# A change to a kernel

A Trainium2 kernel in Tile. Each change is traced through the code before it is run; then its result is given, and at the end why.

## The inputs

From the reference program:

~~~python
D_MODEL = 1024
BATCH = 1
SEQ = 256
DEPTH = 2
CTX_LEN = 256
GRID_W = 64
MIX_WIDTH = D_MODEL
ATTN_HEAD_DIM = 64
ATTN_HEADS = MIX_WIDTH // (2 * ATTN_HEAD_DIM)
ATTN_KV_HEADS = ATTN_HEADS // 4
ATTN_GROUP = ATTN_HEADS // ATTN_KV_HEADS
ATTN_WIDTH = ATTN_HEADS * ATTN_HEAD_DIM
KV_WIDTH = ATTN_KV_HEADS * ATTN_HEAD_DIM
WINDOW = 128
BLOCK = 128
ROPE_BASE = 10000.0
RET_HEADS = 4
RET_WIDTH = MIX_WIDTH - ATTN_WIDTH
RET_V_DIM = RET_WIDTH // RET_HEADS
RET_QK_DIM = RET_V_DIM // 2
RET_QK_WIDTH = RET_HEADS * RET_QK_DIM
CHUNK = 128
IN_WIDTH = ATTN_WIDTH + 2 * KV_WIDTH + 2 * RET_QK_WIDTH + 2 * RET_WIDTH
D_FF = 256 * ((8 * D_MODEL // 3 + 255) // 256)
FFN_RESIDUAL = 0.5
N_MOD = 9
RMS_EPS = 1e-6
GN_EPS = 1e-5
NEG_INF = -1e30
kernel_name = 'hybrid_swa_retention_macaron_dit'
_drawn_inputs = setup_inputs
def setup_inputs(seed: int = 0) -> dict:
    key = jax.random.key(seed)
    ks = jax.random.split(key, 18)
    nrm = jax.random.normal
    f32 = jnp.float32
    base_logit = jnp.log(2.0 ** (5.0 + jnp.arange(RET_HEADS, dtype=f32)) - 1.0)
    return {
        'x': nrm(ks[0], (BATCH, SEQ, D_MODEL), f32),
        'c': nrm(ks[1], (BATCH, D_MODEL), f32),
        'ctx': nrm(ks[2], (BATCH, CTX_LEN, D_MODEL), f32),
        'c_ctx': nrm(ks[3], (D_MODEL,), f32),
        'ada_w': nrm(ks[4], (DEPTH, D_MODEL, N_MOD * D_MODEL), f32) * (0.5 * D_MODEL ** -0.5),
        'ada_b': nrm(ks[5], (DEPTH, N_MOD * D_MODEL), f32) * 0.01,
        'norm_pre': 1.0 + 0.05 * nrm(ks[6], (DEPTH, 3, D_MODEL), f32),
        'norm_post': 1.0 + 0.05 * nrm(ks[7], (DEPTH, 3, D_MODEL), f32),
        'ffn1_wi': nrm(ks[8], (DEPTH, D_MODEL, 2 * D_FF), f32) * D_MODEL ** -0.5,
        'ffn1_wo': nrm(ks[9], (DEPTH, D_FF, D_MODEL), f32) * D_FF ** -0.5,
        'ffn2_wi': nrm(ks[10], (DEPTH, D_MODEL, 2 * D_FF), f32) * D_MODEL ** -0.5,
        'ffn2_wo': nrm(ks[11], (DEPTH, D_FF, D_MODEL), f32) * D_FF ** -0.5,
        'w_in': nrm(ks[12], (DEPTH, D_MODEL, IN_WIDTH), f32) * D_MODEL ** -0.5,
        'w_out': nrm(ks[13], (DEPTH, MIX_WIDTH, D_MODEL), f32) * MIX_WIDTH ** -0.5,
        'attn_sink': 0.5 * nrm(ks[14], (DEPTH, ATTN_HEADS), f32),
        'ret_decay_fwd': base_logit + 0.05 * nrm(ks[15], (DEPTH, RET_HEADS), f32),
        'ret_decay_bwd': base_logit + 0.05 * nrm(ks[16], (DEPTH, RET_HEADS), f32),
        'ret_gn': 1.0 + 0.05 * nrm(ks[17], (DEPTH, RET_WIDTH), f32),
    }
def setup_inputs(seed=0):
    import zlib
    import numpy as np
    out = dict(_drawn_inputs(seed))
    spreads = {}
    factors = {}
    for name, (base, spread) in spreads.items():
        noise = np.random.default_rng([zlib.crc32(name.encode()), seed]).standard_normal(out[name].shape)
        drawn = base * np.exp(spread * noise) if base else spread * noise
        out[name] = jnp.asarray(drawn.astype(out[name].dtype))
    for name, factor in factors.items():
        out[name] = (out[name] * factor).astype(out[name].dtype)
    return out
~~~

## The kernel

This version passes the check below.

~~~python
from contextlib import ExitStack
import concourse.bass as bass
import concourse.tile as tile
from concourse import mybir
from concourse._compat import with_exitstack
from concourse.masks import make_identity
F32 = mybir.dt.float32
R = mybir.dt.float32r
AF = mybir.ActivationFunctionType
ALU = mybir.AluOpType
AX = mybir.AxisListType
P = 128
L = 2
D = 1024
KT = 8
NFF = 22
TOK = 512
LAT = 256
NMOD = 9
RMS_EPS = 1e-6
GN_EPS = 1e-5
NEG = -1e30
@with_exitstack
def hybrid_kernel(ctx: ExitStack, tc: tile.TileContext, A: dict, out: bass.AP):
    nc = tc.nc
    pool = lambda name, bufs, **kw: ctx.enter_context(tc.tile_pool(name=name, bufs=bufs, **kw))
    const = pool("const", 1)
    wp = pool("w", 1)
    act = pool("act", 1)
    t2 = pool("t2", 1)
    ps_p = pool("ps", 8, space=bass.MemoryType.PSUM)
    dram = pool("dram", 1, space=bass.MemoryType.DRAM)
    def psum(shape, name="ps"):
        return ps_p.tile(shape, F32, tag="ps", name=name)
    def t2k(shape, dt=F32, name="t"):
        return t2.tile(shape, dt, tag="t2k", name=name, bufs=24)
    def t4k(shape, dt=F32, name="u"):
        return t2.tile(shape, dt, tag="t4k", name=name, bufs=6)
    def small(shape, name, bufs=4):
        return t2.tile(shape, F32, tag=name, name=name, bufs=bufs)
    ident = const.tile([P, P], F32, name="ident")
    make_identity(nc, ident)
    identr = const.tile([P, P], R, name="identr")
    nc.vector.tensor_copy(identr, ident)
    mhalf = const.tile([P, 4], F32, name="mhalf")
    nc.vector.memset(mhalf, -0.5)
    perm = const.tile([P, 2, P], F32, name="perm")
    trir = const.tile([P, 2, P], R, name="trir")
    gpre = const.tile([P, L, 3, KT], F32, name="gpre")
    rope = const.tile([P, 4, 256], F32, name="rope")
    edge = const.tile([P, 384], F32, name="edge")
    negsink = const.tile([P, L, 8], F32, name="negsink")
    sink = const.tile([P, L, 8], F32, name="sink")
    lg = const.tile([P, L, 2, 4], F32, name="lg")
    lgk = const.tile([P, 4, L, 2, 4], F32, name="lgk")
    shT = const.tile([P, 3, KT, 2], F32, name="shT")
    scT = const.tile([P, 3, KT, 2], F32, name="scT")
    ctile = const.tile([P, KT, 32], F32, name="ctile")
    vz = [const.tile([P, 2, 320], R, name=f"vz{t}") for t in range(4)]
    for v in vz:
        nc.gpsimd.memset(v.bitcast(F32), 0.0)
    h = act.tile([P, 4, D], F32, name="h")
    c_in = small([P, KT, 2], "c_in", 1)
    nc.sync.dma_start(c_in, A["cT"])
    nc.vector.memset(ctile, 0.0)
    nc.scalar.activation(ctile[:, :, 0:2], c_in, AF.Silu)
    for t in range(4):
        nc.gpsimd.dma_start(h[:, t, :], A["tok"][t])
    nc.gpsimd.dma_start(gpre, A["gpre"])
    nc.gpsimd.dma_start(perm, A["perm"])
    tri = t2k([P, 2, P], name="tri")
    nc.gpsimd.dma_start(tri, A["tri"])
    nc.gpsimd.dma_start(sink, A["sink"])
    nc.gpsimd.dma_start(rope, A["rope"])
    nc.gpsimd.dma_start(edge, A["edge"])
    nc.vector.tensor_copy(trir, tri)
    nc.vector.tensor_scalar_mul(negsink, sink, -1.0)
    dec = small([P, 16], "dec", 1)
    nc.gpsimd.dma_start(dec, A["decay"])
    eb = small([P, 16], "eb", 1)
    nc.vector.memset(eb, 2.718281828459045)
    na = small([P, 16], "na", 1)
    nc.vector.tensor_scalar_mul(na, dec, -1.0)
    nc.vector.tensor_tensor(out=na, in0=na, in1=dec, op=ALU.min)
    z = small([P, 16], "z", 1)
    nc.gpsimd.tensor_tensor(out=z, in0=eb, in1=na, op=ALU.pow)
    w = small([P, 16], "wz", 1)
    nc.vector.tensor_scalar_add(w, z, 2.0)
    nc.vector.reciprocal(w, w)
    nc.vector.tensor_mul(w, w, z)
    w2 = small([P, 16], "w2", 1)
    nc.vector.tensor_mul(w2, w, w)
    acc = small([P, 16], "accz", 1)
    nc.vector.tensor_scalar(out=acc, in0=w2, scalar1=1.0 / 19, scalar2=1.0 / 17, op0=ALU.mult, op1=ALU.add)
    for n in (15, 13, 11, 9, 7, 5, 3, 1):
        nc.vector.tensor_mul(acc, acc, w2)
        nc.vector.tensor_scalar_add(acc, acc, 1.0 / n)
    nc.vector.tensor_mul(acc, acc, w)
    nc.vector.tensor_scalar_mul(acc, acc, 2.0)
    nc.vector.tensor_scalar_min(dec, dec, 0.0)
    lgf = lg.rearrange("p l d h -> p (l d h)")
    nc.vector.tensor_sub(lgf, dec, acc)
    for n, v in enumerate((-1.0, 128.0, 256.0, 384.0)):
        nc.vector.tensor_scalar_mul(lgk[:, n].rearrange("p l d h -> p (l d h)"), lgf, v)
    def load_raw(src, shape):
        raw = wp.tile([P, 1024], F32, tag="raw", name="raw", bufs=5)
        n = shape[0] * shape[1]
        nc.sync.dma_start(raw[:, :n], src)
        return raw[:, :n].rearrange("p (a b) -> p a b", a=shape[0])
    def load_w(src, shape):
        raw = load_raw(src, shape)
        hi = wp.tile([P, shape[0], shape[1]], R, tag="whi", name="whi", bufs=3)
        lo = wp.tile([P, shape[0], shape[1]], R, tag="wlo", name="wlo", bufs=3)
        nc.scalar.activation(hi, raw, AF.Copy)
        nc.vector.tensor_sub(lo, raw, hi.bitcast(F32))
        return hi, lo
    def mm3(ps, shi, slo, mhi, mlo, first, last):
        nc.tensor.matmul(ps, lhsT=shi, rhs=mhi, start=first, stop=False)
        nc.tensor.matmul(ps, lhsT=shi, rhs=mlo, start=False, stop=False)
        nc.tensor.matmul(ps, lhsT=slo, rhs=mhi, start=False, stop=last)
    gdram = {}
    def ada_steps(l, m):
        ps = psum([P, 256], "ps_ada")
        for k in range(KT):
            wr = load_raw(A["ada_w"][l, m, k], (1, D))
            for j in range(4):
                nc.tensor.matmul(ps[32 * j:32 * j + 32, :], lhsT=ctile[:, k, :],
                                 rhs=wr[:, 0, 256 * j:256 * j + 256], start=(k == 0), stop=(k == KT - 1))
            yield
        ab = small([P, 256], "ab", 1)
        nc.gpsimd.dma_start(ab, A["ada_b"][l, m])
        mod = small([P, 256], "mod", 1)
        nc.vector.tensor_add(mod, ps, ab)
        sub, kind = divmod(m, 3)
        if kind == 2:
            gp = small([P, 256], "ab", 1)
            nc.gpsimd.dma_start(gp, A["gpost"][l, sub])
            nc.vector.scalar_tensor_tensor(out=mod, in0=mod, scalar=(1.0 if sub == 1 else 0.5), in1=gp,
                                           op0=ALU.mult, op1=ALU.mult)
            gd = dram.tile([P, 256], F32, name=f"gd{l}{m}", tag=f"gd{l}{m}")
            nc.gpsimd.dma_start(gd, mod)
            gdram[l, sub] = gd
        else:
            pt = psum([P, 2, P], "ps_mt")
            for c2 in range(2):
                nc.tensor.transpose(pt[:, c2, :], mod[:, 128 * c2:128 * c2 + 128], ident)
            dst = shT if kind == 0 else scT
            for s in range(2):
                v = pt.rearrange("p c (j r) -> p j c r", r=32)[:, :, :, s]
                o = dst[:, sub, :, s].rearrange("p (j c) -> p j c", c=2)
                if kind == 0:
                    nc.vector.tensor_copy(o, v)
                else:
                    g = gpre[:, l, sub, :].rearrange("p (j c) -> p j c", c=2)
                    nc.vector.scalar_tensor_tensor(out=o, in0=v, scalar=1.0, in1=g, op0=ALU.add, op1=ALU.mult)
        yield
    class Filler:
        def __init__(self):
            self.todo = []
        def add(self, l, ms):
            self.todo += [ada_steps(l, m) for m in ms]
        def step(self, n=1):
            while self.todo and n > 0:
                try:
                    next(self.todo[0])
                    n -= 1
                except StopIteration:
                    self.todo.pop(0)
        def drain(self):
            self.step(10 ** 6)
    ada = Filler()
    def gate_tiles(l, sub, streams):
        gt = act.tile([P, 2, 4, 256], F32, tag="gm", name="gate")
        rows = gdram[l, sub].rearrange("(j r) c -> r j c", r=32)
        for s in range(streams):
            nc.sync.dma_start(gt[:, s], rows[s:s + 1].to_broadcast([P, 4, 256]))
        return [gt[:, s].rearrange("p j c -> p (j c)") for s in range(streams)]
    xns = {}
    def rsqrt(v):
        r = small([P, 1], "rstd", 12)
        nc.gpsimd.tensor_tensor(out=r, in0=v, in1=mhalf[:, 0:1], op=ALU.pow)
        return r
    def pre_scale(t):
        x = t4k([P, D], name="xn")
        ss = small([P, 1], "ss", 12)
        nc.scalar.activation(x, h[:, t, :], AF.Square, scale=D ** -0.5, accum_out=ss)
        nc.vector.tensor_scalar_add(ss, ss, RMS_EPS)
        nc.vector.tensor_scalar_mul(x, h[:, t, :], rsqrt(ss))
        xns[t] = x
    def pre_norm(sub, streams):
        uhi = act.tile([P, KT, TOK], R, tag="uhi", name="uhi")
        ulo = act.tile([P, KT, TOK], R, tag="ulo", name="ulo")
        for s in range(streams):
            xn = [xns.pop(2 * s), xns.pop(2 * s + 1)]
            for k2 in range(0, KT, 2):
                pt = psum([P, 2, 256], "ps_tr")
                for k in (0, 1):
                    for i in (0, 1):
                        nc.tensor.transpose(pt[:, k, 128 * i:128 * i + 128],
                                            xn[i][:, 128 * (k2 + k):128 * (k2 + k) + 128], ident)
                uf = t2k([P, 2, 256], name="uf")
                cols = slice(256 * s, 256 * s + 256)
                for k in (0, 1):
                    sc, sh = scT[:, sub, k2 + k, s:s + 1], shT[:, sub, k2 + k, s:s + 1]
                    nc.scalar.activation(uf[:, k, :], pt[:, k, :], AF.Identity, scale=sc, bias=sh)
                nc.vector.tensor_copy(uhi[:, k2:k2 + 2, cols], uf)
                nc.vector.tensor_sub(ulo[:, k2:k2 + 2, cols], uf, uhi[:, k2:k2 + 2, cols].bitcast(F32))
        return uhi, ulo
    def post_half(y, gates, t, half):
        junk = small([P, 512], "junk", 1)
        ss = small([P, 1], "ssy", 12)
        nc.scalar.activation(junk, y, AF.Square, scale=D ** -0.5, accum_out=ss)
        x = t2k([P, 512], name="x")
        nc.vector.tensor_mul(x, y, gates[t // 2][:, 512 * half:512 * half + 512])
        return ss, x
    def post_norm(parts, t, then):
        st = small([P, 1], "ssum", 12)
        nc.vector.scalar_tensor_tensor(out=st, in0=parts[0][0], scalar=RMS_EPS, in1=parts[1][0],
                                       op0=ALU.add, op1=ALU.add)
        r = rsqrt(st)
        for i in (0, 1):
            hh = h[:, t, 512 * i:512 * i + 512]
            nc.vector.scalar_tensor_tensor(out=hh, in0=parts[i][1], scalar=r, in1=hh, op0=ALU.mult, op1=ALU.add)
            if then == "out":
                nc.sync.dma_start(out[128 * t:128 * t + 128, 512 * i:512 * i + 512], hh)
    def finish(parts, t, nt, then):
        post_norm(parts, t, then)
        if then != "out":
            if t:
                pre_scale(t - 1)
            if t == nt - 1:
                pre_scale(t)
    def ffn(l, name, sub, streams, nfill, then):
        n = LAT * streams
        nt = n // P
        uhi, ulo = pre_norm(sub, streams)
        wi, wo = A[name + "_wi"], A[name + "_wo"]
        g = []
        for f in range(NFF):
            w4 = [load_w(wi[l, 2 * f + ab], (KT, P)) for ab in range(2)]
            gf = t2k([P, n], name="g")
            spans = [(LAT * s, LAT * s + LAT) for s in range(streams)] if f == 0 else [(0, n)]
            for c0, c1 in spans:
                ps = [psum([P, c1 - c0], "ps_up") for _ in range(2)]
                order = [(k, ab) for k in range(KT) for ab in range(2)] if f == 0 else \
                        [(k, ab) for ab in range(2) for k in range(KT)]
                for k, ab in order:
                    hi, lo = w4[ab]
                    mm3(ps[ab], hi[:, k, :], lo[:, k, :], uhi[:, k, c0:c1], ulo[:, k, c0:c1], k == 0, k == KT - 1)
                nc.scalar.activation(gf[:, c0:c1], ps[0], AF.Silu)
                nc.vector.tensor_mul(gf[:, c0:c1], gf[:, c0:c1], ps[1])
            g.append(gf)
            ada.step(nfill * (f + 1) // NFF - nfill * f // NFF)
        gates = gate_tiles(l, sub, streams)
        parts = [[None, None] for _ in range(nt)]
        for half in range(2):
            ys = [psum([P, 512], "ps_dn") for _ in range(nt)]
            def prep(c):
                hi, lo = load_w(wo[l, half, :, 1024 * c:1024 * c + 1024], (2, 512))
                ghi = t4k([P, 2, n], R, name="ghi")
                glo = t4k([P, 2, n], R, name="glo")
                for i in (0, 1):
                    nc.scalar.activation(ghi[:, i, :], g[2 * c + i], AF.Copy)
                    nc.vector.tensor_sub(glo[:, i, :], g[2 * c + i], ghi[:, i, :].bitcast(F32))
                return hi, lo, ghi, glo
            def mm(c, w4, t):
                hi, lo, ghi, glo = w4
                for i in (0, 1):
                    f = 2 * c + i
                    cs = slice(128 * t, 128 * t + 128)
                    nc.tensor.matmul(ys[t], lhsT=ghi[:, i, cs], rhs=hi[:, i, :], start=(f == 0), stop=False)
                    nc.tensor.matmul(ys[t], lhsT=glo[:, i, cs], rhs=hi[:, i, :], start=False, stop=False)
                    nc.tensor.matmul(ys[t], lhsT=ghi[:, i, cs], rhs=lo[:, i, :], start=False, stop=(f == NFF - 1))
            n_c = NFF // 2
            for c in range(n_c - 2):
                w4 = prep(c)
                for t in range(nt):
                    mm(c, w4, t)
            tail = [(c, prep(c)) for c in (n_c - 2, n_c - 1)]
            for t in range(nt):
                for c, w4 in tail:
                    mm(c, w4, t)
                parts[t][half] = post_half(ys[t], gates, t, half)
                if half:
                    finish(parts[t], t, nt, then)
    def mixer(l, last):
        streams = 1 if last else 2
        nq = LAT * streams
        nt = nq // P
        uhi, ulo = pre_norm(1, 2)
        gn = t2.tile([P, 512], F32, tag="gn", name="gn", bufs=1)
        nc.gpsimd.dma_start(gn, A["gn"][:, l, :])
        fill = Filler()
        def proj_T(ct, n, done):
            hi, lo = load_w(A["w_in"][l, ct], (KT, P))
            ps = psum([P, n], "ps_pj")
            for k in range(KT):
                mm3(ps, hi[:, k, :], lo[:, k, :], uhi[:, k, :n], ulo[:, k, :n], k == 0, k == KT - 1)
                if k % 2:
                    yield
            done(ps)
        def proj_tok(c0, n_t, done):
            pss = [psum([P, 512], "ps_pk") for _ in range(n_t)]
            for c in range(4):
                hi, lo = load_w(A["w_in_t"][l, c0, c], (2, 512))
                for t in range(n_t):
                    for i in (0, 1):
                        k = 2 * c + i
                        cs = slice(128 * t, 128 * t + 128)
                        nc.tensor.matmul(pss[t], lhsT=uhi[:, k, cs], rhs=hi[:, i, :], start=(k == 0), stop=False)
                        nc.tensor.matmul(pss[t], lhsT=ulo[:, k, cs], rhs=hi[:, i, :], start=False, stop=False)
                        nc.tensor.matmul(pss[t], lhsT=uhi[:, k, cs], rhs=lo[:, i, :], start=False, stop=(k == KT - 1))
                    yield
            done(pss)
        def roped(ps, n, which, scale=1.0):
            qf = t2k([P, n], name="qf")
            nc.scalar.activation(qf, ps, AF.Copy, scale=scale)
            rotate(qf, which)
            return qf
        def rotate(qf, which):
            pp = psum([P, LAT], "ps_pm")
            nc.tensor.matmul(pp, lhsT=perm[:, which, :], rhs=qf[:, :LAT], start=True, stop=True)
            tmp = t2k([P, LAT], name="rt")
            nc.vector.tensor_mul(tmp, pp, rope[:, 2 * which + 1, :])
            nc.vector.tensor_mul(qf[:, :LAT], qf[:, :LAT], rope[:, 2 * which, :])
            nc.vector.tensor_add(qf[:, :LAT], qf[:, :LAT], tmp)
        def hi_over_lo(qf, n):
            qe = t2k([P, n], R, name="qe")
            qo = t2k([P, n], R, name="qo")
            nc.scalar.activation(qe[0:64], qf[0:64], AF.Copy)
            nc.vector.tensor_sub(qe[64:128], qf[0:64], qe[0:64].bitcast(F32))
            nc.scalar.activation(qo[64:128], qf[64:128], AF.Copy)
            nc.scalar.activation(qo[0:64], qo[64:128].bitcast(F32), AF.Copy)
            nc.vector.tensor_sub(qo[64:128], qf[64:128], qo[64:128].bitcast(F32))
            return [qe, qo]
        def twice(qf, n):
            r = []
            for par in range(2):
                a, b = 64 * par, 64 * (1 - par)
                zh = t2k([P, n], R, name="zh")
                zl = t2k([P, n], R, name="zl")
                nc.scalar.activation(zh[a:a + 64], qf[a:a + 64], AF.Copy)
                nc.vector.tensor_sub(zl[a:a + 64], qf[a:a + 64], zh[a:a + 64].bitcast(F32))
                nc.scalar.activation(zh[b:b + 64], zh[a:a + 64].bitcast(F32), AF.Copy)
                nc.vector.tensor_copy(zl[b:b + 64], zl[a:a + 64].bitcast(F32))
                r.append((zh, zl))
            return r
        kst, qst = [], []
        def values(ps):
            vf = t2k([P, TOK], name="vf")
            nc.vector.tensor_copy(vf, ps)
            vt = psum([P, 4, P], "ps_vt")
            for t in range(4):
                nc.tensor.transpose(vt[:, t, :], vf[:, 128 * t:128 * t + 128], ident)
                src = vt[:, t, :].rearrange("p (g d) -> p g d", g=2)
                v = vz[t][:, :, 64:320].rearrange("p w (g c) -> p w g c", g=2)
                nc.scalar.activation(v[:, 0, :, 0:64], src, AF.Copy)
                nc.vector.tensor_sub(v[:, 1, :, 0:64], src, v[:, 0, :, 0:64].bitcast(F32))
        mixA = act.tile([P, 4, nq], F32, tag="gm", name="mixA")
        pT = {}
        def scores(g, qt, hh):
            hd = 4 * g + hh
            k0 = 0 if qt < 2 else LAT
            nk = TOK - k0
            qs = slice(128 * qt, 128 * qt + 128)
            ps = psum([P, nk], "ps_sc")
            nc.tensor.matmul(ps, lhsT=qst[hd][:, qs], rhs=kst[g][0][:, k0:], start=True, stop=False)
            nc.tensor.matmul(ps, lhsT=qst[hd][:, qs], rhs=kst[g][1][:, k0:], start=False, stop=(qt >= 2))
            if qt < 2:
                c0 = 128 * (1 - qt)
                nc.tensor.matmul(ps[:, c0:c0 + 128], lhsT=identr, rhs=trir[:, qt, :], start=False, stop=True)
            mx = small([P, 1], "mx", 8)
            nc.vector.tensor_reduce(out=mx, in_=ps, op=ALU.max, axis=AX.X)
            nc.vector.tensor_scalar(out=mx, in0=mx, scalar1=-0.125, scalar2=negsink[:, l, hd:hd + 1],
                                    op0=ALU.mult, op1=ALU.min)
            p = t2k([P, nk], name="p")
            den = small([P, 2], "den", 8)
            nc.scalar.activation(p, ps, AF.Exp, bias=mx, scale=0.125, accum_out=den[:, 0:1])
            nc.scalar.activation(den[:, 1:2], sink[:, l, hd:hd + 1], AF.Exp, bias=mx)
            rd = small([P, 1], "rd", 8)
            nc.vector.tensor_add(rd, den[:, 0:1], den[:, 1:2])
            nc.vector.reciprocal(rd, rd)
            nc.vector.tensor_scalar_mul(p, p, rd)
            return p
        def weights_T(g, qt, hh, p):
            nkt = 4 if qt < 2 else 2
            if hh < 2:
                pT[g, qt, hh] = [t4k([P, nkt, 2, P], R, name="pT") for _ in range(2)]
            pt = psum([P, nkt, P], "ps_pt")
            for k in range(nkt):
                nc.tensor.transpose(pt[:, k, :], p[:, 128 * k:128 * k + 128], ident)
            ph, pl = pT[g, qt, hh % 2]
            nc.scalar.activation(ph[:, :, hh // 2, :], pt, AF.Copy)
            nc.vector.tensor_sub(pl[:, :, hh // 2, :], pt, ph[:, :, hh // 2, :].bitcast(F32))
        def weighted(g, qt):
            k0 = 0 if qt < 2 else 2
            po = psum([P, 2, P], "ps_po")
            steps = [(k, par, w) for par in range(2) for k in range(4 - k0) for w in range(3)]
            for i, (k, par, w) in enumerate(steps):
                c0 = 128 * g + 64 * (1 - par)
                nc.tensor.matmul(po, lhsT=vz[k0 + k][:, int(w == 1), c0:c0 + 128],
                                 rhs=pT[g, qt, par][int(w == 2)][:, k], start=(i == 0), stop=(i == len(steps) - 1))
            nc.vector.tensor_copy(mixA[:, 2 * g:2 * g + 2, 128 * qt:128 * qt + 128], po)
        def queries(ps):
            qst.extend(hi_over_lo(roped(ps, nq, 0), nq))
        def proj_first():
            w2 = [load_w(A["w_in"][l, ct], (KT, P)) for ct in (4, 0)]
            kf, qf = t2k([P, TOK], name="kf"), t2k([P, nq], name="qf")
            for s in range(2):
                c0, c1 = LAT * s, LAT * s + LAT
                use = [(w2[0], kf)] + ([(w2[1], qf)] if s < streams else [])
                ps = [psum([P, LAT], "ps_pj") for _ in use]
                for k in range(KT):
                    for p_, ((hi, lo), _) in zip(ps, use):
                        mm3(p_, hi[:, k, :], lo[:, k, :], uhi[:, k, c0:c1], ulo[:, k, c0:c1], k == 0, k == KT - 1)
                for p_, (_, f) in zip(ps, use):
                    nc.scalar.activation(f[:, c0:c1], p_, AF.Copy)
                    if s == 0:
                        rotate(f, 0)
            kst.extend(twice(kf, TOK))
            qst.extend(hi_over_lo(qf, nq))
        proj_first()
        fill.todo = [proj_T(5, TOK, values), proj_T(1, nq, queries)]
        fill.drain()
        qrs, krs, vr, sg = [], [], [], []
        def ret_values(pss):
            for ps in pss:
                v2 = t4k([P, 4, 2, P], R, name="vr")
                src = ps.rearrange("p (h e) -> p h e", h=4)
                nc.scalar.activation(v2[:, :, 0, :], src, AF.Copy)
                nc.vector.tensor_sub(v2[:, :, 1, :], src, v2[:, :, 0, :].bitcast(F32))
                vr.append(v2)
        def ret_gates(pss):
            for ps in pss:
                s_ = t2k([P, 512], name="sg")
                nc.scalar.activation(s_, ps, AF.Silu)
                nc.vector.tensor_mul(s_, s_, gn)
                sg.append(s_)
        fill.todo = [proj_T(2, nq, queries), proj_T(3, nq, queries)]
        fill.todo += [proj_T(6 + pr, nq, lambda ps: qrs.extend(twice(roped(ps, nq, 1), nq))) for pr in range(2)]
        fill.todo += [proj_T(8 + pr, TOK, lambda ps: krs.extend(hi_over_lo(roped(ps, TOK, 1, scale=0.125), TOK)))
                      for pr in range(2)]
        fill.todo += [proj_tok(1, nt, ret_gates)]
        pieces = 24 + 4 * nt
        heads = [(g, qt, hh) for g in range(2) for qt in range(nt) for hh in range(4)]
        ahead = 2
        ps_ = {}
        for i in range(len(heads) + ahead + 1):
            if i < len(heads):
                if heads[i][0] == 1:
                    while len(qst) < 8:
                        fill.step()
                ps_[i] = scores(*heads[i])
            fill.step(pieces * (i + 1) // len(heads) - pieces * i // len(heads))
            j = i - ahead
            if 0 <= j < len(heads):
                weights_T(*heads[j], ps_.pop(j))
            j -= 1
            if j >= 0 and heads[j][2] == 3:
                weighted(*heads[j][:2])
        fill.drain()
        def decay(hd):
            lf, lb = lg[:, l, 0, hd:hd + 1], lg[:, l, 1, hd:hd + 1]
            k = lambda n, d: lgk[:, n, l, d, hd:hd + 1]
            a1 = t2k([P, 384], name="a1")
            a2 = t2k([P, 384], name="a2")
            nc.vector.tensor_scalar(out=a1, in0=edge, scalar1=0.0, scalar2=lf, op0=ALU.max, op1=ALU.mult)
            nc.vector.tensor_scalar(out=a2, in0=edge, scalar1=0.0, scalar2=k(0, 1), op0=ALU.min, op1=ALU.mult)
            nc.vector.tensor_add(a1, a1, a2)
            dt = t2k([P, 384], name="dt")
            nc.scalar.activation(dt, a1, AF.Exp)
            wt = t2k([P, 2, 256], name="wt")
            wb = t2k([P, 2, 256], name="wb")
            for b in range(2):
                nc.scalar.activation(wt[:, b, :], edge[:, 128:384], AF.Exp, scale=lf, bias=k(2 - b, 0))
                nc.scalar.activation(wb[:, b, :], edge[:, 128:384], AF.Exp, scale=k(0, 1), bias=k(2 + b, 1))
            nc.vector.tensor_add(wt, wt, wb)
            return (dt[:, 128:384], dt[:, 0:256]), (wt[:, 0, :], wt[:, 1, :])
        ret_p = {}
        def ret_scores(hd):
            ks, (zh, zl) = krs[hd], qrs[hd]
            dt, wt = decay(hd)
            for s in range(streams):
                q0 = LAT * s
                both = []
                for k0, mask in [(0, dt), (LAT, wt)] if s == 0 else [(LAT, dt)]:
                    ps = psum([P, 2, 256], "ps_rs")
                    for b in range(2):
                        st = ks[:, k0 + 128 * b:k0 + 128 * b + 128]
                        nc.tensor.matmul(ps[:, b, :], lhsT=st, rhs=zh[:, q0:q0 + 256], start=True, stop=False)
                        nc.tensor.matmul(ps[:, b, :], lhsT=st, rhs=zl[:, q0:q0 + 256], start=False, stop=True)
                    pm = t2k([P, 2, 256], name="pm")
                    for b in range(2):
                        nc.vector.tensor_mul(pm[:, b, :], ps[:, b, :], mask[b])
                    hi = t2k([P, 2, 256], R, name="pmh")
                    lo = t2k([P, 2, 256], R, name="pml")
                    nc.scalar.activation(hi, pm, AF.Copy)
                    nc.vector.tensor_sub(lo, pm, hi.bitcast(F32))
                    both += [(x[:, b, :], k0 // P + b) for b in range(2) for x in (hi, lo)]
                ret_p[hd, s] = both
        ret_y = {}
        def ret_out(hd):
            for s in range(streams):
                both = ret_p.pop((hd, s))
                for i in range(2):
                    qt = 2 * s + i
                    py = psum([P, 2, P], "ps_ry")
                    for n_, (pp, kt) in enumerate(both):
                        nc.tensor.matmul(py, lhsT=pp[:, 128 * i:128 * i + 128], rhs=vr[kt][:, hd], start=(n_ == 0),
                                         stop=(n_ == len(both) - 1))
                    y = small([P, P], "yr", 8)
                    y2 = small([P, P], "yr2", 1)
                    nc.scalar.activation(y2, py[:, 1, :], AF.Copy)
                    nc.vector.tensor_add(y, py[:, 0, :], y2)
                    st = small([P, 6], "bst", 8)
                    mv = small([P, 2], "bmv", 8)
                    nc.vector.bn_stats(out=st, in_=y)
                    nc.vector.bn_aggr(out=mv, in_=st)
                    nc.vector.tensor_scalar_add(mv[:, 1:2], mv[:, 1:2], GN_EPS)
                    r = rsqrt(mv[:, 1:2])
                    nc.vector.tensor_scalar(out=y, in0=y, scalar1=mv[:, 0:1], scalar2=r, op0=ALU.subtract, op1=ALU.mult)
                    nc.vector.tensor_mul(y, y, sg[qt][:, 128 * hd:128 * hd + 128])
                    ret_y[hd, qt] = y
        def ret_T(hd):
            po = psum([P, nq], "ps_ro")
            for qt in range(nt):
                nc.tensor.transpose(po[:, 128 * qt:128 * qt + 128], ret_y.pop((hd, qt)), ident)
            nc.scalar.activation(mhi[:, 4 + hd, :nq], po, AF.Copy)
            nc.vector.tensor_sub(mlo[:, 4 + hd, :nq], po, mhi[:, 4 + hd, :nq].bitcast(F32))
        fill.todo = [proj_tok(0, 4, ret_values)]
        ret_scores(0)
        fill.step(8)
        ret_scores(1)
        fill.drain()
        mhi = act.tile([P, KT, TOK], R, tag="uhi", name="mhi")
        mlo = act.tile([P, KT, TOK], R, tag="ulo", name="mlo")
        ys = {}
        parts = [[None, None] for _ in range(nt)]
        def wout(half, first, tail):
            if first:
                for t in range(nt):
                    ys[t, half] = psum([P, 512], "ps_wo")
            def mm(c, w2, t):
                hi, lo = w2
                ts_ = slice(128 * t, 128 * t + 128)
                for i in (0, 1):
                    k = 2 * c + i
                    y = ys[t, half]
                    nc.tensor.matmul(y, lhsT=mhi[:, k, ts_], rhs=hi[:, i, :], start=(k == 0), stop=False)
                    nc.tensor.matmul(y, lhsT=mlo[:, k, ts_], rhs=hi[:, i, :], start=False, stop=False)
                    nc.tensor.matmul(y, lhsT=mhi[:, k, ts_], rhs=lo[:, i, :], start=False, stop=(k == KT - 1))
            load = lambda c: load_w(A["w_out"][l, half, :, 1024 * c:1024 * c + 1024], (2, 512))
            for c in first:
                w2 = load(c)
                for t in range(nt):
                    mm(c, w2, t)
                    yield
            if tail:
                ws = [(c, load(c)) for c in tail]
                for t in range(nt):
                    for c, w2 in ws:
                        mm(c, w2, t)
                    parts[t][half] = post_half(ys[t, half], gates, t, half)
                    if half:
                        finish(parts[t], t, nt, "norm")
                    yield
        for k in range(4):
            nc.scalar.activation(mhi[:, k, :nq], mixA[:, k, :], AF.Copy)
            nc.vector.tensor_sub(mlo[:, k, :nq], mixA[:, k, :], mhi[:, k, :nq].bitcast(F32))
        gates = gate_tiles(l, 1, streams)
        fill.todo = [wout(0, (0, 1), ())]
        ret_out(0)
        for hd in range(4):
            if hd + 2 < 4:
                ret_scores(hd + 2)
            fill.step(nt // 2)
            ret_T(hd)
            if hd + 1 < 4:
                ret_out(hd + 1)
        fill.todo += [wout(0, (), (2, 3)), wout(1, (0, 1), (2, 3))]
        fill.drain()
    ada.add(0, (1, 0))
    ada.drain()
    for t in range(4):
        pre_scale(t)
    for l in range(L):
        last = l == L - 1
        ada.add(l, (2, 4, 3, 5, 7, 6, 8))
        ffn(l, "ffn1", 0, 2, 63, "norm")
        ada.drain()
        mixer(l, last)
        if not last:
            ada.add(1, (1, 0))
        ffn(l, "ffn2", 2, 1 if last else 2, 18, "out" if last else "norm")
        ada.drain()
def _constants(np):
    f = np.float32
    base = f(10000.0)
    inv = base ** (-np.arange(16, dtype=f) / f(16))
    row = np.repeat(np.arange(4, dtype=f), 64)[:, None] * inv
    col = np.tile(np.arange(64, dtype=f), 4)[:, None] * inv
    invr = base ** (-np.linspace(0.0, 1.0, 32, dtype=f))
    ar = np.arange(256, dtype=f)[:, None] * invr
    d = np.arange(128) % 64
    rope = np.zeros((128, 4, 256), f)
    perm = np.zeros((128, 2, 128), f)
    for p in range(128):
        a = (row if d[p] < 32 else col)[:, d[p] % 16]
        rope[p, 0] = np.cos(a)
        rope[p, 1] = np.sin(a) if d[p] % 32 >= 16 else -np.sin(a)
        perm[p - d[p] + d[p] // 32 * 32 + (d[p] + 16) % 32, 0, p] = 1
        a = ar[:, d[p] % 32]
        rope[p, 2] = np.cos(a)
        rope[p, 3] = np.sin(a) if d[p] >= 32 else -np.sin(a)
        perm[p - d[p] + (d[p] + 32) % 64, 1, p] = 1
    edge = (np.arange(384)[None, :] - 128 - np.arange(128)[:, None]).astype(f)
    i, j = np.arange(128)[:, None], np.arange(128)[None, :]
    tri = np.stack([np.where(j <= i, 0, NEG), np.where(j >= i, 0, NEG)], 1).astype(f)
    return {"rope": rope, "perm": perm, "edge": edge, "tri": tri}
def _layout(np, inp):
    c = np.ascontiguousarray
    a = dict(_constants(np))
    a["tok"] = c(np.concatenate([inp["x"].reshape(256, D), inp["ctx"].reshape(256, D)]).reshape(4, 128, D))
    a["cT"] = c(np.stack([inp["c"].reshape(D), inp["c_ctx"].reshape(D)], -1).reshape(KT, 128, 2).transpose(1, 0, 2))
    a["ada_w"] = c(inp["ada_w"].reshape(L, KT, 128, NMOD, D).transpose(0, 3, 1, 2, 4))
    def rows(v):
        out = np.zeros(v.shape[:-1] + (4, 32, 256), v.dtype)
        out[..., 0, :] = out[..., 1, :] = v.reshape(v.shape[:-1] + (4, 256))
        return c(out.reshape(v.shape[:-1] + (128, 256)))
    a["ada_b"] = rows(inp["ada_b"].reshape(L, NMOD, D))
    a["gpost"] = rows(inp["norm_post"])
    a["gpre"] = c(inp["norm_pre"].reshape(L, 3, KT, 128).transpose(3, 0, 1, 2))
    for n in ("ffn1", "ffn2"):
        wi = inp[n + "_wi"].reshape(L, KT, 128, 2, NFF, 128).transpose(0, 4, 3, 2, 1, 5)
        a[n + "_wi"] = c(wi).reshape(L, 2 * NFF, 128, 1024)
        wo = inp[n + "_wo"].reshape(L, NFF, 128, 2, 512).transpose(0, 3, 2, 1, 4)
        a[n + "_wo"] = c(wo).reshape(L, 2, 128, NFF * 512)
    w = inp["w_in"]
    ct = w[:, :, :1280].reshape(L, KT, 128, 10, 128).transpose(0, 3, 2, 1, 4)
    a["w_in"] = c(ct).reshape(L, 10, 128, 1024)
    wt = w[:, :, 1280:].reshape(L, 4, 2, 128, 2, 512).transpose(0, 4, 1, 3, 2, 5)
    a["w_in_t"] = c(wt).reshape(L, 2, 4, 128, 1024)
    a["w_out"] = c(inp["w_out"].reshape(L, KT, 128, 2, 512).transpose(0, 3, 2, 1, 4)).reshape(L, 2, 128, KT * 512)
    a["sink"] = c(np.broadcast_to(inp["attn_sink"][None], (128, L, 8)))
    dec = np.stack([inp["ret_decay_fwd"], inp["ret_decay_bwd"]], 1).reshape(1, L * 8)
    a["decay"] = c(np.broadcast_to(dec, (128, L * 8)))
    a["gn"] = c(np.broadcast_to(inp["ret_gn"][None], (128, L, 512)))
    return a
def kernel(**inputs):
    import numpy as np
    import concourse.bacc as bacc
    from concourse.bass_utils import run_bass_kernel_spmd as run
    arrays = _layout(np, {k: np.asarray(v) for k, v in inputs.items()})
    nc = bacc.Bacc("TRN2", target_bir_lowering=False, num_devices=1)
    aps = {n: nc.dram_tensor("in_" + n, a.shape, mybir.dt.from_np(a.dtype), kind="ExternalInput").ap()
           for n, a in arrays.items()}
    out = nc.dram_tensor("out_h", (LAT, D), F32, kind="ExternalOutput").ap()
    with tile.TileContext(nc, schedule_with_timeline_sim=True) as tc:
        hybrid_kernel(tc, aps, out)
    r = run(nc, [{"in_" + n: a for n, a in arrays.items()}], core_ids=[0])
    return r.results[0]["out_h"].reshape(1, LAT, D)
~~~

## The check

Each version is built for the chip and then run in the instruction-level simulator with its race detector on. The run must end, and the outputs must be finite and agree with the reference within bounds. A version can fail by a data race, a semaphore race, a deadlock, NaN or inf, wrong values, a read of memory that it has not written, or a refusal by the build. The simulator fills memory that was never written with NaN and refuses most reads of bytes that still belong to an earlier tile. Tile gives a tile its slot at its first write; tiles of one tag take their slots in the order in which the code first writes them, while other ready work may be reordered; a deadlock over slots is found when the kernel is built.

## Change 1, to the kernel above

~~~diff
--- before.py
+++ after.py
@@ -35,7 +35,7 @@
     def t2k(shape, dt=F32, name="t"):
         return t2.tile(shape, dt, tag="t2k", name=name, bufs=24)
     def t4k(shape, dt=F32, name="u"):
-        return t2.tile(shape, dt, tag="t4k", name=name, bufs=6)
+        return t2.tile(shape, dt, tag="t4k", name=name, bufs=4)
     def small(shape, name, bufs=4):
         return t2.tile(shape, F32, tag=name, name=name, bufs=bufs)
     ident = const.tile([P, P], F32, name="ident")
@@ -53,8 +53,11 @@
     sink = const.tile([P, L, 8], F32, name="sink")
     lg = const.tile([P, L, 2, 4], F32, name="lg")
     lgk = const.tile([P, 4, L, 2, 4], F32, name="lgk")
-    shT = const.tile([P, 3, KT, 2], F32, name="shT")
-    scT = const.tile([P, 3, KT, 2], F32, name="scT")
+    gpost = const.tile([P, L, 3, KT], F32, name="gpost")
+    adab = const.tile([P, L, NMOD, KT], F32, name="adab")
+    shT = const.tile([P, 3, 2, KT], F32, name="shT")
+    scT = const.tile([P, 3, 2, KT], F32, name="scT")
+    cbc = const.tile([P, 2, D], F32, name="cbc")
     ctile = const.tile([P, KT, 32], F32, name="ctile")
     vz = [const.tile([P, 2, 320], R, name=f"vz{t}") for t in range(4)]
     for v in vz:
@@ -67,12 +70,16 @@
     for t in range(4):
         nc.gpsimd.dma_start(h[:, t, :], A["tok"][t])
     nc.gpsimd.dma_start(gpre, A["gpre"])
+    nc.gpsimd.dma_start(adab, A["ada_b"])
     nc.gpsimd.dma_start(perm, A["perm"])
     tri = t2k([P, 2, P], name="tri")
     nc.gpsimd.dma_start(tri, A["tri"])
     nc.gpsimd.dma_start(sink, A["sink"])
     nc.gpsimd.dma_start(rope, A["rope"])
     nc.gpsimd.dma_start(edge, A["edge"])
+    nc.gpsimd.dma_start(gpost, A["gpost"])
+    nc.gpsimd.dma_start(cbc, A["c2"].to_broadcast([P, 2, D]))
+    nc.scalar.activation(cbc, cbc, AF.Silu)
     nc.vector.tensor_copy(trir, tri)
     nc.vector.tensor_scalar_mul(negsink, sink, -1.0)
     dec = small([P, 16], "dec", 1)
@@ -119,41 +126,59 @@
         nc.tensor.matmul(ps, lhsT=shi, rhs=mlo, start=False, stop=False)
         nc.tensor.matmul(ps, lhsT=slo, rhs=mhi, start=False, stop=last)
     gdram = {}
-    def ada_steps(l, m):
+    def ada_done(l, m, v):
+        sub, kind = divmod(m, 3)
+        for st in range(2):
+            b = adab[:, l, m, :]
+            if kind == 0:
+                nc.vector.tensor_add(shT[:, sub, st, :], v[:, st, :], b)
+            elif kind == 1:
+                nc.vector.tensor_add(v[:, st, :], v[:, st, :], b)
+                nc.vector.scalar_tensor_tensor(out=scT[:, sub, st, :], in0=v[:, st, :], scalar=1.0,
+                                               in1=gpre[:, l, sub, :], op0=ALU.add, op1=ALU.mult)
+            else:
+                nc.vector.tensor_add(v[:, st, :], v[:, st, :], b)
+                nc.vector.scalar_tensor_tensor(out=v[:, st, :], in0=v[:, st, :], scalar=(1.0 if sub == 1 else 0.5),
+                                               in1=gpost[:, l, sub, :], op0=ALU.mult, op1=ALU.mult)
+        if kind == 2:
+            pt = psum([2 * KT, P], "ps_mt")
+            nc.tensor.transpose(pt, v.rearrange("p s k -> p (s k)"), ident)
+            row = small([2 * KT, P], "grow", 1)
+            nc.vector.tensor_copy(row, pt)
+            gd = dram.tile([2, D], F32, name=f"gd{l}{m}", tag=f"gd{l}{m}")
+            nc.gpsimd.dma_start(gd.rearrange("s (k c) -> (s k) c", c=P), row)
+            gdram[l, sub] = gd
+    def ada_first(m):
         ps = psum([P, 256], "ps_ada")
         for k in range(KT):
-            wr = load_raw(A["ada_w"][l, m, k], (1, D))
+            wr = load_raw(A["ada_w0"][m, k], (1, D))
             for j in range(4):
                 nc.tensor.matmul(ps[32 * j:32 * j + 32, :], lhsT=ctile[:, k, :],
                                  rhs=wr[:, 0, 256 * j:256 * j + 256], start=(k == 0), stop=(k == KT - 1))
+        mod = t2k([P, 256], name="mod")
+        nc.vector.tensor_copy(mod, ps)
+        pt = psum([P, 2, P], "ps_mt")
+        for c2 in range(2):
+            nc.tensor.transpose(pt[:, c2, :], mod[:, 128 * c2:128 * c2 + 128], ident)
+        v = small([P, 2, KT], "adav", 2)
+        for st in range(2):
+            nc.vector.tensor_copy(v[:, st, :].rearrange("p (j c) -> p j c", c=2),
+                                  pt.rearrange("p c (j r) -> p j c r", r=32)[:, :, :, st])
+        ada_done(0, m, v)
+    def ada_steps(l, m):
+        acc = small([P, 2, 2, KT], "adacc", 2)
+        for k in range(KT):
+            wr = load_raw(A["ada_w"][l, m, k], (2, 512))
+            for st in range(2):
+                for i in range(2):
+                    junk = small([P, 512], "ajunk", 1)
+                    nc.vector.scalar_tensor_tensor(out=junk, in0=wr[:, i, :], scalar=1.0,
+                                                   in1=cbc[:, st, 512 * i:512 * i + 512], op0=ALU.mult, op1=ALU.mult,
+                                                   accum_out=acc[:, i, st, k:k + 1])
             yield
-        ab = small([P, 256], "ab", 1)
-        nc.gpsimd.dma_start(ab, A["ada_b"][l, m])
-        mod = small([P, 256], "mod", 1)
-        nc.vector.tensor_add(mod, ps, ab)
-        sub, kind = divmod(m, 3)
-        if kind == 2:
-            gp = small([P, 256], "ab", 1)
-            nc.gpsimd.dma_start(gp, A["gpost"][l, sub])
-            nc.vector.scalar_tensor_tensor(out=mod, in0=mod, scalar=(1.0 if sub == 1 else 0.5), in1=gp,
-                                           op0=ALU.mult, op1=ALU.mult)
-            gd = dram.tile([P, 256], F32, name=f"gd{l}{m}", tag=f"gd{l}{m}")
-            nc.gpsimd.dma_start(gd, mod)
-            gdram[l, sub] = gd
-        else:
-            pt = psum([P, 2, P], "ps_mt")
-            for c2 in range(2):
-                nc.tensor.transpose(pt[:, c2, :], mod[:, 128 * c2:128 * c2 + 128], ident)
-            dst = shT if kind == 0 else scT
-            for s in range(2):
-                v = pt.rearrange("p c (j r) -> p j c r", r=32)[:, :, :, s]
-                o = dst[:, sub, :, s].rearrange("p (j c) -> p j c", c=2)
-                if kind == 0:
-                    nc.vector.tensor_copy(o, v)
-                else:
-                    g = gpre[:, l, sub, :].rearrange("p (j c) -> p j c", c=2)
-                    nc.vector.scalar_tensor_tensor(out=o, in0=v, scalar=1.0, in1=g, op0=ALU.add, op1=ALU.mult)
-        yield
+        v = small([P, 2, KT], "adav", 2)
+        nc.vector.tensor_add(v, acc[:, 0], acc[:, 1])
+        ada_done(l, m, v)
     class Filler:
         def __init__(self):
             self.todo = []
@@ -171,7 +196,7 @@
     ada = Filler()
     def gate_tiles(l, sub, streams):
         gt = act.tile([P, 2, 4, 256], F32, tag="gm", name="gate")
-        rows = gdram[l, sub].rearrange("(j r) c -> r j c", r=32)
+        rows = gdram[l, sub].rearrange("s (j c) -> s j c", c=256)
         for s in range(streams):
             nc.sync.dma_start(gt[:, s], rows[s:s + 1].to_broadcast([P, 4, 256]))
         return [gt[:, s].rearrange("p j c -> p (j c)") for s in range(streams)]
@@ -201,7 +226,7 @@
                 uf = t2k([P, 2, 256], name="uf")
                 cols = slice(256 * s, 256 * s + 256)
                 for k in (0, 1):
-                    sc, sh = scT[:, sub, k2 + k, s:s + 1], shT[:, sub, k2 + k, s:s + 1]
+                    sc, sh = scT[:, sub, s, k2 + k:k2 + k + 1], shT[:, sub, s, k2 + k:k2 + k + 1]
                     nc.scalar.activation(uf[:, k, :], pt[:, k, :], AF.Identity, scale=sc, bias=sh)
                 nc.vector.tensor_copy(uhi[:, k2:k2 + 2, cols], uf)
                 nc.vector.tensor_sub(ulo[:, k2:k2 + 2, cols], uf, uhi[:, k2:k2 + 2, cols].bitcast(F32))
@@ -230,7 +255,7 @@
                 pre_scale(t - 1)
             if t == nt - 1:
                 pre_scale(t)
-    def ffn(l, name, sub, streams, nfill, then):
+    def ffn(l, name, sub, streams, fill, then):
         n = LAT * streams
         nt = n // P
         uhi, ulo = pre_norm(sub, streams)
@@ -250,7 +275,7 @@
                 nc.scalar.activation(gf[:, c0:c1], ps[0], AF.Silu)
                 nc.vector.tensor_mul(gf[:, c0:c1], gf[:, c0:c1], ps[1])
             g.append(gf)
-            ada.step(nfill * (f + 1) // NFF - nfill * f // NFF)
+            ada.step(fill[0] * (f + 1) // NFF - fill[0] * f // NFF)
         gates = gate_tiles(l, sub, streams)
         parts = [[None, None] for _ in range(nt)]
         for half in range(2):
@@ -276,6 +301,8 @@
                 w4 = prep(c)
                 for t in range(nt):
                     mm(c, w4, t)
+                d = half * (n_c - 2) + c
+                ada.step(fill[1] * (d + 1) // (2 * n_c - 4) - fill[1] * d // (2 * n_c - 4))
             tail = [(c, prep(c)) for c in (n_c - 2, n_c - 1)]
             for t in range(nt):
                 for c, w4 in tail:
@@ -579,20 +606,19 @@
                 ret_out(hd + 1)
         fill.todo += [wout(0, (), (2, 3)), wout(1, (0, 1), (2, 3))]
         fill.drain()
-    ada.add(0, (1, 0))
-    ada.drain()
+    ada_first(1)
+    ada_first(0)
     for t in range(4):
         pre_scale(t)
+    ada.add(0, (2, 4, 3, 5, 7, 6, 8))
     for l in range(L):
         last = l == L - 1
-        ada.add(l, (2, 4, 3, 5, 7, 6, 8))
-        ffn(l, "ffn1", 0, 2, 63, "norm")
+        ffn(l, "ffn1", 0, 2, (36, 20) if l == 0 else (28, 8), "norm")
         ada.drain()
         mixer(l, last)
         if not last:
-            ada.add(1, (1, 0))
-        ffn(l, "ffn2", 2, 1 if last else 2, 18, "out" if last else "norm")
-        ada.drain()
+            ada.add(1, (1, 0, 2, 4, 3, 5, 7, 6, 8))
+        ffn(l, "ffn2", 2, 1 if last else 2, (28, 8), "out" if last else "norm")
 def _constants(np):
     f = np.float32
     base = f(10000.0)
@@ -622,13 +648,11 @@
     a = dict(_constants(np))
     a["tok"] = c(np.concatenate([inp["x"].reshape(256, D), inp["ctx"].reshape(256, D)]).reshape(4, 128, D))
     a["cT"] = c(np.stack([inp["c"].reshape(D), inp["c_ctx"].reshape(D)], -1).reshape(KT, 128, 2).transpose(1, 0, 2))
-    a["ada_w"] = c(inp["ada_w"].reshape(L, KT, 128, NMOD, D).transpose(0, 3, 1, 2, 4))
-    def rows(v):
-        out = np.zeros(v.shape[:-1] + (4, 32, 256), v.dtype)
-        out[..., 0, :] = out[..., 1, :] = v.reshape(v.shape[:-1] + (4, 256))
-        return c(out.reshape(v.shape[:-1] + (128, 256)))
-    a["ada_b"] = rows(inp["ada_b"].reshape(L, NMOD, D))
-    a["gpost"] = rows(inp["norm_post"])
+    a["c2"] = c(np.stack([inp["c"].reshape(D), inp["c_ctx"].reshape(D)])[None])
+    a["ada_w0"] = c(inp["ada_w"][0].reshape(KT, 128, NMOD, D)[:, :, :2].transpose(2, 0, 1, 3))
+    a["ada_w"] = c(inp["ada_w"].reshape(L, D, NMOD, KT, 128).transpose(0, 2, 3, 4, 1))
+    a["ada_b"] = c(inp["ada_b"].reshape(L, NMOD, KT, 128).transpose(3, 0, 1, 2))
+    a["gpost"] = c(inp["norm_post"].reshape(L, 3, KT, 128).transpose(3, 0, 1, 2))
     a["gpre"] = c(inp["norm_pre"].reshape(L, 3, KT, 128).transpose(3, 0, 1, 2))
     for n in ("ffn1", "ffn2"):
         wi = inp[n + "_wi"].reshape(L, KT, 128, 2, NFF, 128).transpose(0, 4, 3, 2, 1, 5)
~~~

### Trace

1. Hunks in order:
 - `t4k` bufs 6→4.
 - New const tiles `gpost`, `adab`, `cbc`; `shT`/`scT` become [P,3,2,KT].
 - Three new gpsimd DMAs and an in-place Silu on `cbc`.
 - `ada_steps` is split into `ada_done`, `ada_first` (PE) and `ada_steps` (DVE with `accum_out`); new tags adav, adacc, ajunk, grow.
 - `gd` becomes [2, D], and `gate_tiles` reads it as `s (j c)`.
 - `pre_norm` indices are swapped.
 - `ffn` takes a `fill` pair and steps `ada` in the down loop too.
 - The main sequence is reordered, and host layouts change for c2, ada_w0, ada_w, ada_b, gpost.

2. `t4k` at 4, attention. `weights_T` allocates two tiles at hh=0 and two at hh=1, all held until `weighted(g, qt)`. At i=6, j=4 runs `weights_T` for the next qt at hh=0, and only then does j=3 run `weighted`. Six slots covered 4+2; four do not. Is this a cycle? The activation writing the new `ph` waits for `weighted` of the previous group. Those matmuls read the old pT tiles and `vz` and write a new `po`; none reads the new `ph`. On PE only the transposes into `ps_pt` precede them, and these need `p` and a bank. Ready work may pass a blocked write, so `weighted` is placed and the four slots return.

3. That argument needs a bank for `po`, which follows `ps_pt` in tag order. With `proj_tok` open the held banks are 4 `ps_pk`, at most two `ps_sc`, and one `ps_pt`: 7, with `po` the eighth. Could a leftover `ps_pj` make nine? It would have to be stuck on t2k. `proj_T(9)` completes past piece 24, near i=19. By then the g=0 queries (4) and keys (2) are dead; live are 4 `qst`, 2 `kst`, 8 `qrs`, 4 `krs`, about 3 `p`, and `qf`/`rt`: 23 of 24. The leftover bank drains.

4. `t4k`, retention. `vr` takes four slots after every `weighted` is written, and `ret_out(3)` releases them before the `xn` writes of `finish`. All ret_out calls precede the tail wouts, so this order holds.

5. `t4k`, ffn tail. `tail` holds 2×(ghi, glo) = 4 slots. At half=1, t=1, `pre_scale(0)` wants a fifth, freed only by `mm(c, w4, 3)`. Does mm for t=2 or 3 need `xn`? It reads ghi/glo/hi/lo and writes `ys[t]`, which has held its bank since c=0. The four slots then free and the four `xn` fill them until `pre_norm`. In the c loop, two tiles per c give double buffering.

6. SBUF sum, bytes per partition, before the change.
 - const: 21008.
 - w: 20480+12288+12288 = 45056.
 - act: 16384+8192+16384+16384 = 57344.
 - t2: 49152+24576+2048, plus smalls 64+448+2048 (ab, mod)+192+2048+128+4096+512+256 = 85568.
 - Total 208976.
 - Change: −8192 −2048 +192+576+8192+256+128+2048+512 = +1664, giving 210640.

7. Correction for padding to 32 bytes: four 12-slot [P,1] tags add 1344, mx/rd 448, den 192, bst 64, bmv 192, mhalf 16: 2256. New total 212896, against 224−16 KiB = 212992. It fits by 96 bytes. The Trainium skill's SBUF page gives the usable size as about 208 KiB, and any hidden constants of the builder are not printed, so this margin is the weakest point. The printed tiles still fit.

8. `ada_w` layout: (L, D, NMOD, KT, 128) transposed (0,2,3,4,1) makes `[l, m, k]` a [128, D] block whose row p is output 128k+p. `load_raw(.., (2, 512))` gives halves i, matched with `cbc[:, st, 512*i:...]`. `acc[:, i, st, k]` is written for all 2×2×8 entries, then `acc[:, 0] + acc[:, 1]` is [P,2,KT]. Nothing is read unwritten, provided `accum_out` overwrites with the sum; its seed rule is not printed. `junk` shares one slot among DVE writes only, a matter Tile's semaphores cover. Both SBUF inputs start at partition 0, so the VectorE quadrant hazard is absent.

9. `cbc`: c2 is [1,2,D], broadcast to [P,2,D], then Silu over 2048 elements, written before any `ada_steps` read. `adab` and `gpost` are loaded under the names read; both host transposes put p first and k last.

10. `ada_first(m)`: `ada_w0` is (2, KT, 128, D), so `[m, k]` is right for m=1 and 0. The four 32-column outputs sit in distinct quadrants, so each `start` clears only its own. `ctile` has 32 columns, so all 128 partitions of `ps` are written before the copy. `pt` column 32j+st of block c is output 256j+128c+p, that is k=2j+c, matching `(j c)`.

11. `ada_done` kind 2: transpose of [P,16] with `ident` gives [16,P] in PSUM; DVE copies to `row`, then SBUF to DRAM. Row s*8+k lands at s*1024+128k, contiguous. `rows[s:s+1]` is [1,4,256], as the broadcast needs. `pre_norm` takes `[:, sub, s, k:k+1]`, a [P,1] operand on the new layout.

12. Are `gdram` and modulation entries ready in trace order? Layer 0: 7×8=56 steps, (36,20); m=2 finishes on step 9, before `gate_tiles(0,0)`; `ada.drain()` completes m=8 before the mixer. Then 9×8=72 steps: ffn2 runs 36, finishing 1, 0, 2, 4 and half of 3. Layer 1's `pre_norm(0)` needs 1 and 0 (done at step 17), and its gate needs m=2 (step 25). The other 36 run in ffn1, then drain. Overwrites: `scT` sub 1 for layer 1 comes after mixer 0; sub 2 comes after ffn2's `pre_norm`. The half-built `adacc` crosses only into ffn1, with two slots.

13. PSUM in the down loop: `ps_mt` beside four `ys` makes five. Half 1's `ys` follow half 0's, whose `post_half` needs no later bank. `gm` and `raw` keep their reader order; raw's new reader is DVE and waits on `cbc`, `acc` and the one `ajunk` slot.

14. Weighing: layouts, step counts and the slot waits close. The riskiest new access is the fifth pT write under four `t4k` slots, closed because `weighted` reads only the earlier group's tiles and still finds a bank. Space is tight by about 96 padded bytes, the chief route to a refusal, with a slot deadlock behind it. The forecast is that the version passes.

Verdict before the run: it passes the check (chance of passing: 77 in 100).

### Result

The version was refused by the build.

~~~text
ValueError: Not enough space for pool "t2" with 78.625 kb per partition, max_allocated=0 in MemoryType.SB. There was 78.5625 kb per partition left
  Pool allocated at kernel.py:26
  line 683, in kernel: hybrid_kernel(tc, aps, out)
~~~

## Trying a fix

The build gives pool `t2` 78.5625 KiB per partition and it needs 78.625: 64 bytes short. With each slot padded to 32 bytes, the code's `t2` tags add up to 80512 bytes, exactly 78.625 KiB. Step 7's padded total of 212896 therefore agrees on `t2`; the 80448 bytes left show that 160 bytes are gone outside it, 64 more than that step's 96-byte margin allowed, likely space the builder reserves. The set-off line is `cbc`, 8192 bytes, with `ajunk`, 2048, beyond what `t4k` gave back. A repair must free at least 64 bytes. The decay setup holds seven one-use 64-byte tags. `eb` and `na` are dead after the `pow`, `z` after `tensor_mul(w, w, z)`, so `w`, `w2` and `acc` can take their slots, which leaves the loop buffers whole.

~~~diff
--- before.py
+++ after.py
@@ -92,11 +92,11 @@
     z = small([P, 16], "z", 1)
     nc.gpsimd.tensor_tensor(out=z, in0=eb, in1=na, op=ALU.pow)
-    w = small([P, 16], "wz", 1)
+    w = small([P, 16], "eb", 1)
     nc.vector.tensor_scalar_add(w, z, 2.0)
     nc.vector.reciprocal(w, w)
     nc.vector.tensor_mul(w, w, z)
-    w2 = small([P, 16], "w2", 1)
+    w2 = small([P, 16], "na", 1)
     nc.vector.tensor_mul(w2, w, w)
-    acc = small([P, 16], "accz", 1)
+    acc = small([P, 16], "z", 1)
     nc.vector.tensor_scalar(out=acc, in0=w2, scalar1=1.0 / 19, scalar2=1.0 / 17, op0=ALU.mult, op1=ALU.add)
     for n in (15, 13, 11, 9, 7, 5, 3, 1):
~~~

Three tags of 64 bytes go, so `t2` needs 80320 bytes against 80448, with 128 to spare. Each reused slot's last reader comes before its new first write and needs nothing from the new tile, so no cycle arises. What remains is whatever the refusal hid: the four `t4k` slots, which hold in the order of the code, and whether `accum_out` overwrites with a plain sum. The last is the larger doubt. Chance of passing: 82 in 100.

The patched version passed the check.

The run confirms the cure: the tiles now fit, nothing that the refusal hid failed, and the `accum_out` sums came out within bounds. The patched version was not run on a chip. It gives up nothing and adds no order, because `w`, `w2` and `acc` already depend on the last readers of the slots they take. No run tested the three reuses apart. Dropping two of the eight `mx` slots would free exactly the missing 64 bytes by this count; that was not run. The 160 bytes of the try are the whole difference from 212992, so they exceed the 96-byte margin by 64. The reserve by the builder remains a guess.

## Why change 1 failed

A pool must fit, with every slot of every tag, in what the other pools leave in each partition; the message reports that `t2` did not. Before the change the larger `t4k` was paid for: the printed tiles came to 211232 bytes, 1600 below what proved usable. The change grew them by 1664.

On a chip. The build refuses this version, so no program exists and nothing reaches a chip.

The trace in hindsight. Step 7 went wrong in its last comparison: "It fits by 96 bytes." Its sum is exact: `const` 29984, `w` 45056, `act` 57344 and the `t2` tags. The first three make 132384, and with the space that the message leaves for `t2` the usable total is 212832, not 212992. Which allocation holds the difference is not printed.

The step took "≈208 KiB" from the SBUF page as an exact capacity. It named hidden builder constants as the weak point, then concluded "The printed tiles still fit". A margin of 96 bytes against an approximate figure could not support that. The printed code gave both the growth and the thinness of the margin.

Step 14 ranked refusal for space as the chief risk but still forecast a pass. The patched version passes with `t4k` at four buffers, so the slot waits closed in steps 2 to 5 did not deadlock there.

To carry over. When a change trades one pool's buffers for new tiles, add up every tag with 32-byte padding. Treat a margin of about a hundred bytes against the approximate 208 KiB as a likely refusal, because here 160 bytes of it were already gone.
